# A change to a kernel

A Trainium2 kernel in Tile for eight cores. Each change is traced through the code before it is run; then its result is given, and at the end why.

## The inputs

From the reference program:

~~~python
D_MODEL = 1024
BATCH = 1
SEQ = 1024
DEPTH = 1
D_MIX = D_MODEL
D_ATTN = D_MIX // 2
D_POOL = D_MIX - D_ATTN
N_DIFF_HEADS = 4
DIFF_QK_DIM = D_ATTN // (2 * N_DIFF_HEADS)
DIFF_V_DIM = 2 * DIFF_QK_DIM
POOL_WINDOWS = (2, 4, 8, 16)
N_POOL_GROUPS = len(POOL_WINDOWS)
POOL_GROUP_DIM = D_POOL // N_POOL_GROUPS
D_IN_PROJ = 3 * D_ATTN + D_POOL
N_EXPERTS = 32
TOP_K = 4
D_FF = D_MODEL
SWIGLU_LIMIT = 7.0
SWIGLU_ALPHA = 1.702
Q_BLOCK = 128
MOE_BLOCK = 128
RMS_EPS = 1e-5
kernel_name = "hymba_style_diffattn_pool_moe_block"
_drawn_inputs = setup_float32
def setup_float32(seed: int = 0) -> dict:
    key = jax.random.key(0)
    ks = jax.random.split(key, 24)
    f32 = jnp.float32
    L = DEPTH
    def nrm(k, shape, scale):
        return jax.random.normal(k, shape, f32) * scale
    return {
        "x": nrm(ks[0], (BATCH, SEQ, D_MODEL), 1.0),
        "norm1_g": 1.0 + nrm(ks[1], (L, D_MODEL), 0.02),
        "w_in": nrm(ks[2], (L, D_MODEL, D_IN_PROJ), D_MODEL ** -0.5),
        "lambda_q1": nrm(ks[3], (L, DIFF_QK_DIM), 0.1),
        "lambda_k1": nrm(ks[4], (L, DIFF_QK_DIM), 0.1),
        "lambda_q2": nrm(ks[5], (L, DIFF_QK_DIM), 0.1),
        "lambda_k2": nrm(ks[6], (L, DIFF_QK_DIM), 0.1),
        "subln_g": 1.0 + nrm(ks[7], (L, DIFF_V_DIM), 0.02),
        "w_pool": nrm(ks[8], (L, N_POOL_GROUPS, POOL_GROUP_DIM, POOL_GROUP_DIM), POOL_GROUP_DIM ** -0.5),
        "b_pool": nrm(ks[9], (L, N_POOL_GROUPS, POOL_GROUP_DIM), 0.01),
        "pool_scale": 1.0 + nrm(ks[10], (L, D_POOL), 0.02),
        "w_out": nrm(ks[11], (L, D_MIX, D_MODEL), D_MIX ** -0.5),
        "norm2_g": 1.0 + nrm(ks[12], (L, D_MODEL), 0.02),
        "router_w": nrm(ks[13], (L, D_MODEL, N_EXPERTS), D_MODEL ** -0.5),
        "router_b": nrm(ks[14], (L, N_EXPERTS), 0.01),
        "w_gate": nrm(ks[15], (L, N_EXPERTS, D_MODEL, D_FF), D_MODEL ** -0.5),
        "b_gate": nrm(ks[16], (L, N_EXPERTS, D_FF), 0.01),
        "w_up": nrm(ks[17], (L, N_EXPERTS, D_MODEL, D_FF), D_MODEL ** -0.5),
        "b_up": nrm(ks[18], (L, N_EXPERTS, D_FF), 0.01),
        "w_down": nrm(ks[19], (L, N_EXPERTS, D_FF, D_MODEL), D_FF ** -0.5),
        "b_down": nrm(ks[20], (L, N_EXPERTS, D_MODEL), 0.01),
        "final_g": 1.0 + nrm(ks[21], (D_MODEL,), 0.02),
    }
def setup_float32(seed=0):
    import zlib
    import numpy as np
    out = dict(_drawn_inputs(seed))
    spreads = {}
    factors = {'lambda_q2': 34.365,
     'b_gate': 8.0,
     'b_up': 22.425,
     'b_down': 8.0,
     'final_g': 7.554,
     'b_pool': 2.893}
    for name, (base, spread) in spreads.items():
        noise = np.random.default_rng([zlib.crc32(name.encode()), seed]).standard_normal(out[name].shape)
        drawn = base * np.exp(spread * noise) if base else spread * noise
        out[name] = __import__('jax').numpy.asarray(drawn.astype(out[name].dtype))
    for name, factor in factors.items():
        out[name] = (out[name] * factor).astype(out[name].dtype)
    return out
def setup_inputs():
    return {k: jnp.asarray(v).astype(jnp.bfloat16) for k, v in setup_float32(0).items()}
~~~

## The kernel

This version passes the check below. Parts that the changes do not touch are left out, as marked.

~~~python
import contextlib
import ml_dtypes
import numpy as np
import concourse.bass as bass
from concourse import mybir
BF = mybir.dt.bfloat16
F32 = mybir.dt.float32
I32 = mybir.dt.int32
ALU = mybir.AluOpType
ACTF = mybir.ActivationFunctionType
AX = mybir.AxisListType
GROUPS = [list(range(8))]
CAP = 256
TRASH = 1024
NEG = -30000.0 * 1000.0
def input_shard_spec():
    every = ("core_a", "core_b", "hbm")
    four = ("core_a", "core_b")
    return {
        "w_gate": (None, every, None, None),
        "w_up": (None, every, None, None),
        "w_down": (None, every, None, None),
# ... lines 23 to 28 left out
C_ME, C_TRI, C_ONE, C_IOTA, C_PB = 0, 128, 256, 384, 640
N_COMMON = C_PB + 8 * 4 * 5
D_MO, D_M = 0, 128
N_CORE = 128 + 6 * 128
R_G1, R_G2, R_SG, R_PS, R_BP, R_BG, R_BU, N_ROWS = 0, 8, 16, 17, 18, 32, 64, 96
def _tables():
    q = np.arange(128)
    common = np.zeros((128, N_COMMON), np.float32)
    common[:, C_ME:C_ME + 128] = np.where(q[None, :] <= q[:, None], 0, NEG)
    common[:, C_TRI:C_TRI + 128] = q[:, None] <= q[None, :]
    common[:, C_ONE:C_ONE + 128] = 1
    common[:, C_IOTA:C_IOTA + 256] = np.arange(1, 257)[None]
# ... lines 41 to 46 left out
    for pid in range(8):
        par, w = pid % 2, (2, 4, 8, 16)[pid // 2]
        core[pid, :, D_MO:D_MO + 128] = np.where(2 * q[None, :] + 1 <= 2 * q[:, None] + par, 0, NEG)
        for n, (kpar, off, first) in enumerate(
            ((0, 0, 0), (1, 0, 0), (0, 256, 0), (1, 256, 0), (0, 0, 1), (1, 0, 1))
        ):
# ... lines 53 to 58 left out
def kernel(tc, ins, outs):
# ... lines 60 to 65 left out
    hbuf = nc.dram_tensor("hbuf", [1024 + 256, 1024], BF)
    es = contextlib.ExitStack()
    with es:
        cst = es.enter_context(tc.sbuf_pool(name="cst", bufs=1))
        wp = es.enter_context(tc.sbuf_pool(name="wp", bufs=7))
        mid = es.enter_context(tc.sbuf_pool(name="mid", bufs=1))
        pa_cm = tc.sbuf_pool(name="pa", bufs=1)
        pa = pa_cm.__enter__()
        def after(inst, first):
            tc.add_manual_dep(inst.ins, first.ins.name,
                              mybir.DependencyInfo(mybir.DependencyClass.Sync, mybir.DependencyReason.DATA),
                              reason="bulk loads stay behind the exchanges")
        rows = pa.tile([128, 128], BF, name="rows")
        nc.vector.memset(rows[:], 0.0)
        nc.sync.dma_start(rows[0:8, :], ins["norm1_g"][0].rearrange("(k p) -> k p", p=128))
        identt = cst.tile([128, 128], BF, name="identt")
        nc.scalar.dma_start(identt[:], t_ident[:, :])
        ident = identt[:]
        X = pa.tile([128, 8, 1024], BF, name="X", tag="X")
        W = pa.tile([128, 8, 4, 128], BF, name="W")
        xv = ins["x"][0].rearrange("(j p two) d -> two p j d", two=2, p=128)
        for e in range(2):
            for j in range(4):
                (nc.sync if j % 2 == 0 else nc.scalar).dma_start(X[:, e * 4 + j, :], xv[e, :, j, :])
        def row(r, n, src):
            nc.gpsimd.dma_start(rows[r:r + n, :], src)
        row(R_G2, 8, ins["norm2_g"][0].rearrange("(k p) -> k p", p=128))
# ... lines 93 to 97 left out
        pid = nc.partition_id()
# ... lines 99 to 103 left out
        core = cst.tile([128, N_CORE], BF, name="core")
        nc.sync.dma_start(core[:], t_core[bass.ds(pid * 128, 128), :])
        common = cst.tile([128, N_COMMON], BF, name="common")
        nc.sync.dma_start(common[:], t_common[:, :])
        ones = common[:, C_ONE:C_ONE + 128]
        lamt = cst.tile([128, 4, 64], BF, name="lamt")
        for n, key in enumerate(("lambda_q1", "lambda_k1", "lambda_q2", "lambda_k2")):
            nc.gpsimd.dma_start(lamt[:, n, :], ins[key][:, :].to_broadcast([128, 64]))
        wpool = cst.tile([128, 128], BF, name="wpool")
        nc.gpsimd.dma_start(wpool[:], ins["w_pool"][0, 0])
        xo = mid.tile([128, 1024], BF, name="xo")
# ... lines 115 to 117 left out
        g2b = mid.tile([128, 1024], BF, name="g2b")
        nc.sync.dma_start(g2b[:], ins["norm2_g"][:, :].to_broadcast([128, 1024]))
        rw = mid.tile([128, 8, 32], BF, name="rw")
        nc.sync.dma_start(rw[:], ins["router_w"][0].rearrange("(k p) e -> p k e", p=128))
        rbb = mid.tile([128, 32], BF, name="rbb")
        nc.sync.dma_start(rbb[:], ins["router_b"][:, :].to_broadcast([128, 32]))
        wout = wp.tile([128, 8, 1024], BF, name="wout", tag="w")
# ... lines 125 to 127 left out
        zero = cst.tile([128, 512], BF, name="zero")
        nc.gpsimd.memset(zero[:], 0.0)
        wts = {}
        def plan():
            for e in range(4):
                for kind in "gud":
# ... lines 134 to 138 left out
                    t = wp.tile([128, 8, 1024], BF, name=f"w{kind}{e}", tag="w")
# ... lines 140 to 144 left out
        loader = plan()
        def pieces(n, gate=None):
            for _ in range(n):
                d = next(loader, None)
                if d is not None and gate is not None:
                    after(d, gate)
        fgb = mid.tile([128, 1024], BF, name="fgb")
        nc.sync.dma_start(fgb[:], ins["final_g"][:].unsqueeze(0).to_broadcast([128, 1024]))
        bdn = mid.tile([128, 1024], BF, name="bdn")
# ... lines 154 to 158 left out
        def big(shape, dt, name):
            return ps.tile(shape, dt, name=name, tag="big", bufs=2)
        def one(shape, dt, name):
            return ps.tile(shape, dt, name=name, tag="one", bufs=3)
        mhalf = cst.tile([128, 8], F32, name="mhalf")
        nc.gpsimd.memset(mhalf[:], -0.5)
        def rsqrt(dst, src, n, inv):
            t = cst.tile([128, 8], F32, name="rs_t", bufs=3)
            nc.vector.tensor_scalar(t[:, :n], src, inv, 1e-5, ALU.mult, ALU.add)
            nc.gpsimd.tensor_tensor(dst, t[:, :n], mhalf[:, :n], ALU.pow)
        gp = one([128, 8], BF, "gp")
        nc.tensor.transpose(gp[:], rows[0:8, :], ident[0:8, 0:8])
        g1 = cst.tile([128, 8], F32, name="g1")
        nc.vector.tensor_copy(g1[:], gp[:])
        def junk():
            return pa.tile([128, 1024], BF, name="junk", tag="Em", bufs=4)
        ss = pa.tile([128, 8], F32, name="ss")
        rstd = pa.tile([128, 8], F32, name="rstd")
        hT = pa.tile([128, 2, 8, 512], BF, name="hT")
# ... lines 178 to 197 left out
        KVU = pa.tile([128, 8, 384], BF, name="KVU")
        kT = pa.tile([128, 2, 512], BF, name="kT")
# ... lines 200 to 215 left out
        q0 = pa.tile([128, 512], BF, name="q0")
        q1 = pa.tile([128, 512], BF, name="q1")
# ... lines 218 to 225 left out
        rq = pa.tile([128, 4], F32, name="rq")
        nc.vector.tensor_scalar(rq[:], rstd[:, bass.ds(par * 4, 4)], 0.125, None, ALU.mult)
        nrq = pa.tile([128, 4], F32, name="nrq")
        nc.vector.tensor_scalar(nrq[:], rq[:], -1.0, None, ALU.mult)
        lt = cst.tile([128, 2, 64], F32, name="lt")
        nc.gpsimd.tensor_tensor(lt[:, 0], lamt[:, 0], lamt[:, 1], ALU.mult)
        nc.gpsimd.tensor_tensor(lt[:, 1], lamt[:, 2], lamt[:, 3], ALU.mult)
        ls = cst.tile([128, 2], F32, name="ls")
        nc.vector.tensor_reduce(ls[:], lt[:], AX.X, ALU.add)
        le = cst.tile([128, 2], F32, name="le")
        nc.scalar.activation(le[:], ls[:], ACTF.Exp)
        nlam = cst.tile([128, 1], F32, name="nlam")
        nc.vector.scalar_tensor_tensor(nlam[:], le[:, 1:2], -0.2, le[:, 0:1], ALU.add, ALU.subtract)
        SA = pa.tile([128, 8, 64], BF, name="SA")
        SP = pa.tile([128, 8, 64], BF, name="SP")
        so = pa.tile([128, 4], F32, name="so")
        ro = pa.tile([128, 4], F32, name="ro")
        def projvu(e):
            for j2 in range(2):
                vp = one([128, 2, 256], F32, "vp")
                for jj in range(2):
                    j = 2 * j2 + jj
                    n = e * 4 + j
                    for k in range(8):
                        nc.tensor.matmul(vp[:, jj, :], hT[:, e, k, j * 128:(j + 1) * 128], W[:, k, 2:4, :],
                                         start=k == 0, stop=k == 7)
                    nc.scalar.activation(KVU[:, n, 128:384], vp[:, jj, :], ACTF.Copy, scale=rstd[:, n:n + 1])
        st = {}
        O = ps.tile([128, 4, 128], F32, name="O")
        def scores(i):
            n = (i + 1) * 128
            qs = slice(i * 128, n)
            Es = []
            for m, qm in enumerate((q0, q1)):
                S = big([128, 2, 512], F32, "S")
                for e, mask in enumerate((common[:, C_ME:C_ME + 128], core[:, D_MO:D_MO + 128])):
                    nc.tensor.matmul(S[:, e, 0:n], qm[:, qs], kT[:, e, 0:n], start=True, stop=False)
                    nc.tensor.matmul(S[:, e, qs], ident, mask, start=False, stop=True)
                mx = pa.tile([128, 1], F32, name="mx", bufs=4)
                nc.vector.tensor_reduce(mx[:], S[:, :, 0:n], AX.XY, ALU.max)
                nb = pa.tile([128, 1], F32, name="nb", bufs=4)
                nc.vector.tensor_scalar(nb[:], mx[:], nrq[:, i:i + 1], None, ALU.mult)
                Em = pa.tile([128, 2, 512], BF, name="Em", tag="Em", bufs=4)
                sm = pa.tile([128, 1], F32, name="sm", bufs=6)
                ex_ = nc.scalar.activation(Em[:, :, 0:n], S[:, :, 0:n], ACTF.Exp, bias=nb[:], scale=rq[:, i:i + 1],
                                     accum_out=sm[:])
                r = pa.tile([128, 1], F32, name="r", bufs=6)
                nc.vector.reciprocal(r[:], sm[:])
                Es.append((Em, sm, r))
            (E0, s0, r0), (E1, s1, r1) = Es
            rr = pa.tile([128, 1], F32, name="rr", bufs=4)
            nc.vector.scalar_tensor_tensor(rr[:], r1[:], s0[:], nlam[:], ALU.mult, ALU.mult)
            D = pa.tile([128, 128], BF, name="D", bufs=3)
            nc.vector.tensor_scalar(D[:], ident, rr[:], None, ALU.mult)
            st[i] = (E0, E1, D, r0)
            return ex_
        def av(i):
            n = (i + 1) * 128
            E0, E1, D, r0 = st[i]
            ATs = pa.tile([128, 2, 512], BF, name="ATs", bufs=2)
            for e in range(2):
                AT = one([128, 512], F32, "AT")
                for j in range(i + 1):
                    js = slice(j * 128, (j + 1) * 128)
                    nc.tensor.matmul(AT[:, js], E0[:, e, js], ident, start=True, stop=False)
                    nc.tensor.matmul(AT[:, js], E1[:, e, js], D[:], start=False, stop=True)
                (nc.scalar.copy if e else nc.vector.tensor_copy)(ATs[:, e, 0:n], AT[:, 0:n])
            for e in range(2):
                for j in range(i + 1):
                    nc.tensor.matmul(O[:, i, :], ATs[:, e, j * 128:(j + 1) * 128], KVU[:, e * 4 + j, 128:256],
                                     start=e == 0 and j == 0, stop=e == 1 and j == i)
            nc.scalar.activation(jo[:], O[:, i, :], ACTF.Square, scale=r0[:], accum_out=so[:, i:i + 1])
        jo = pa.tile([128, 128], BF, name="jo")
        def subln(lo, hi):
            rsqrt(ro[:, lo:hi], so[:, lo:hi], hi - lo, 1 / 128)
            OT = one([128, 4, 128], BF, "OT")
            for i in range(lo, hi):
                On = pa.tile([128, 128], BF, name="On", bufs=3)
                nc.vector.tensor_scalar(On[:], O[:, i, :], ro[:, i:i + 1], st[i][3][:], ALU.mult, ALU.mult)
                nc.tensor.transpose(OT[:, i, :], On[:], ident)
            nc.scalar.mul(SA[:, 2 * lo:2 * hi, :], OT[:, lo:hi, :].rearrange("p i (d c) -> p (i d) c", d=2), sg[:])
        def pooling():
            zp = one([128, 4, 128], F32, "zp")
            for i in range(4):
                mm = [(j, c) for j, c in ((i, 4 if i == 0 else 0), (4 + i, 5 if i == 0 else 1))]
                if i:
                    mm += [(i - 1, 2), (3 + i, 3)]
                for t, (j, c) in enumerate(mm):
                    nc.tensor.matmul(zp[:, i, :], KVU[:, j, 256:384], core[:, D_M + c * 128:D_M + (c + 1) * 128],
                                     start=t == 0, stop=t == len(mm) - 1)
            zs = pa.tile([128, 512], BF, name="zs")
            nc.vector.tensor_copy(zs[:], zp[:].rearrange("p a b -> p (a b)"))
            yp = one([128, 512], F32, "yp")
            nc.tensor.matmul(yp[:], wpool[:], zs[:], start=True, stop=True)
            nc.scalar.activation(SP[:], yp[:].rearrange("p (d c) -> p d c", d=8), ACTF.Identity,
                                 bias=pbs[:], scale=psc)
        RB = mid.tile([128, 2, 8, 64], BF, name="RB")
        scores(3)
# ... lines 324 to 326 left out
        cp = one([128, 128], BF, "cp")
        nc.tensor.transpose(cp[:], rows[:], ident)
        cols = cst.tile([128, 128], F32, name="cols")
        nc.vector.tensor_copy(cols[:], cp[:])
        bg = cols[:, R_BG:R_BG + 32]
        bu = cst.tile([128, 32], F32, name="bu")
        nc.gpsimd.tensor_scalar_add(bu[:], cols[:, R_BU:R_BU + 32], 1.0)
        sg = cst.tile([128, 1], F32, name="sg")
        nc.gpsimd.tensor_scalar_mul(sg[:], cols[:, R_SG:R_SG + 1], 0.8)
        psc = cols[:, R_PS:R_PS + 1]
        pbs = cst.tile([128, 1], F32, name="pbs")
        nc.gpsimd.tensor_tensor(pbs[:], psc, cols[:, R_BP:R_BP + 1], ALU.mult)
        av(3)
        scores(1)
        av(2)
        pooling()
        gate = scores(0)
        pieces(3, gate)
        subln(2, 4)
        av(1)
        av(0)
        subln(0, 2)
        with tc.collective(replica_groups=GROUPS, shared_outs=[RB[:]], sems=2) as cc:
            inc_p = cc.remote_dma_broadcast_einops(RB[:, 1], SP[:], remote_sem=cc.sems[0],
                                                   rearrange="R p S c -> S p R c")
            inc_a = cc.remote_dma_broadcast_einops(RB[:, 0], SA[:], remote_sem=cc.sems[1],
                                                   rearrange="R p S c -> S p R c")
            cc.wait_inc(cc.sems[0], inc_p, acquire=[RB[:, 1]])
            op = big([128, 1024], F32, "op")
            for f in (4, 5, 6, 7):
                for half in range(2):
                    hs = slice(half * 512, half * 512 + 512)
                    c = f % 4
                    nc.tensor.matmul(op[:, hs], RB[:, 1, 2 * c:2 * c + 2, :].rearrange("p r c -> p (r c)"),
                                     wout[:, f, hs], start=f == 4, stop=False)
            cc.wait_inc(cc.sems[1], inc_a, acquire=[RB[:, 0]])
        identf = cst.tile([128, 128], F32, name="identf")
        nc.gpsimd.tensor_copy(identf[:], ident)
        rwg = mid.tile([128, 8, 32], F32, name="rwg")
        nc.gpsimd.tensor_tensor(rwg[:], rw[:], cols[:, R_G2:R_G2 + 8].unsqueeze(2).to_broadcast([128, 8, 32]), ALU.mult)
        x1 = mid.tile([128, 1024], F32, name="x1")
        s2 = mid.tile([128, 2], F32, name="s2")
        x1T = pa.tile([128, 8, 128], F32, name="x1T", tag="X")
        for half in range(2):
            hs = slice(half * 512, half * 512 + 512)
            for c in range(4):
                mm = nc.tensor.matmul(op[:, hs], RB[:, 0, 2 * c:2 * c + 2, :].rearrange("p r c -> p (r c)"),
                                         wout[:, c, hs], start=False, stop=c == 3)
                if c == 0:
                    first = mm
            if half == 0:
                pieces(4, first)
            nc.vector.tensor_tensor(x1[:, hs], op[:, hs], xo[:, hs], ALU.add)
            nc.scalar.activation(junk()[:, hs], x1[:, hs], ACTF.Square, scale=1 / 32, accum_out=s2[:, half:half + 1])
            xt = one([128, 4, 128], F32, "xt")
            for k in range(4):
                nc.tensor.transpose(xt[:, k, :], x1[:, half * 512 + k * 128:half * 512 + (k + 1) * 128], identf[:])
            (nc.scalar.copy if half else nc.vector.tensor_copy)(x1T[:, half * 4:half * 4 + 4, :], xt[:])
        t2 = mid.tile([128, 1], F32, name="t2")
        nc.vector.tensor_scalar(t2[:], s2[:, 0:1], s2[:, 1:2], 1e-5, ALU.add, ALU.add)
        r2 = mid.tile([128, 1], F32, name="r2")
        nc.gpsimd.tensor_tensor(r2[:], t2[:], mhalf[:, 0:1], ALU.pow)
        h2 = mid.tile([128, 1024], BF, name="h2")
        for half in range(2):
            hs = slice(half * 512, half * 512 + 512)
            nc.vector.scalar_tensor_tensor(h2[:, hs], x1[:, hs], r2[:], g2b[:, hs], ALU.mult, ALU.mult)
        Gall = mid.tile([128, 8, 32], F32, name="Gall")
        with tc.collective(replica_groups=GROUPS, shared_outs=[hbuf[0:1024, :], Gall[:]], sems=2) as cc:
            inc_h = cc.remote_dma_broadcast_einops(hbuf[0:1024, 0:512], h2[:, 0:512], remote_sem=cc.sems[0],
                                                   repeat="R p n -> S (R p) n")
            lp = one([128, 32], F32, "lp")
            for k in range(8):
                nc.tensor.matmul(lp[:], x1T[:, k, :], rwg[:, k, :], start=k == 0, stop=k == 7)
            lg = mid.tile([128, 32], F32, name="lg")
            nc.vector.scalar_tensor_tensor(lg[:], lp[:], r2[:], rbb[:], ALU.mult, ALU.add)
            v8 = mid.tile([128, 8], F32, name="v8")
            i8 = mid.tile([128, 8], mybir.dt.uint32, name="i8")
            nc.vector.max(v8[:], lg[:])
            nc.vector.max_index(i8[:], v8[:], lg[:])
            nv = mid.tile([128, 1], F32, name="nv")
            nc.vector.tensor_scalar(nv[:], v8[:, 0:1], -1.0, None, ALU.mult)
            ex = mid.tile([128, 4], F32, name="ex")
            es_ = mid.tile([128, 1], F32, name="es_")
            nc.scalar.activation(ex[:], v8[:, 0:4], ACTF.Exp, bias=nv[:], accum_out=es_[:])
            i8f = mid.tile([128, 8], F32, name="i8f")
            nc.vector.tensor_scalar(i8f[:], i8[:], 1.0, None, ALU.add)
            er = mid.tile([128, 1], F32, name="er")
            nc.vector.reciprocal(er[:], es_[:])
            gt = mid.tile([128, 4], F32, name="gt")
            nc.vector.tensor_scalar(gt[:], ex[:], er[:], None, ALU.mult)
            G = mid.tile([128, 32], F32, name="G")
            io32 = common[:, C_IOTA:C_IOTA + 32]
            nc.vector.tensor_scalar(G[:], io32, i8f[:, 0:1], gt[:, 0:1], ALU.is_equal, ALU.mult)
            gk = mid.tile([128, 3, 32], F32, name="gk")
            for k in range(1, 4):
                nc.vector.tensor_scalar(gk[:, k - 1], io32, i8f[:, k:k + 1], gt[:, k:k + 1], ALU.is_equal, ALU.mult)
                nc.vector.tensor_tensor(G[:], G[:], gk[:, k - 1], ALU.add)
            inc_g = cc.remote_dma_broadcast_einops(Gall[:], G[:], remote_sem=cc.sems[1],
                                                   repeat="R p e -> S p R e")
            inc_h += cc.remote_dma_broadcast_einops(hbuf[0:1024, 512:1024], h2[:, 512:1024], remote_sem=cc.sems[0],
                                                    repeat="R p n -> S (R p) n")
            cc.wait_inc(cc.sems[1], inc_g, acquire=[Gall[:]])
            cc.wait_inc(cc.sems[0], inc_h, acquire=[hbuf[0:1024, :]])
        ps_cm.__exit__(None, None, None)
        pa_cm.__exit__(None, None, None)
        mo = es.enter_context(tc.sbuf_pool(name="mo", bufs=1))
        pm = es.enter_context(tc.psum_pool(name="pm", bufs=1))
        Gl = mo.tile([128, 8, 4], F32, name="Gl")
        got = nc.vector.tensor_copy(Gl[:], Gall[:, :, bass.ds(pid * 4, 4)])
        pieces(4, got)
        mask = mo.tile([128, 8, 4], BF, name="mask")
        nc.vector.tensor_scalar(mask[:], Gl[:], 0.0, None, ALU.is_gt)
        R5 = mo.tile([128, 8, 4, 5], BF, name="R5")
        nc.gpsimd.tensor_copy(R5[:].rearrange("p a b c -> p (a b c)"), common[:, C_PB:])
        nc.vector.tensor_copy(R5[:, :, :, 3], Gl[:])
        nc.vector.tensor_tensor(R5[:, :, :, 4], Gl[:], R5[:, :, :, 3], ALU.subtract)
        pp = pm.tile([128, 8, 4], F32, name="pp", tag="s", bufs=1)
        nc.tensor.matmul(pp[:], common[:, C_TRI:C_TRI + 128], mask[:], start=True, stop=False)
        for b in range(7):
            nc.tensor.matmul(pp[:, b + 1:8, :], ones, mask[:, b:b + 1, :].to_broadcast([128, 7 - b, 4]),
                             start=False, stop=b == 6)
        posm = mo.tile([128, 8, 4], F32, name="posm")
        nc.vector.tensor_tensor(posm[:], pp[:], mask[:], ALU.mult)
        ct = pm.tile([128, 4], F32, name="ct", tag="s", bufs=1)
        for b in range(8):
            nc.tensor.matmul(ct[:], ones, mask[:, b, :], start=b == 0, stop=b == 7)
        cnt = mo.tile([128, 4], I32, name="cnt")
        nc.vector.tensor_scalar(cnt[:], ct[:], 32.0, float(CAP), ALU.max, ALU.min)
        iota = common[:, C_IOTA:C_IOTA + CAP]
        toff = mo.tile([128, 2], F32, name="toff")
        nc.gpsimd.iota(toff[:], [[128, 2]], base=TRASH, channel_multiplier=1, allow_small_or_imprecise_dtypes=True)
        idxs, gsl, xgs = {}, {}, {}
        def lists(e):
            Sel = mo.tile([128, 8, CAP], BF, name="Sel", bufs=2)
            for b in range(8):
                nc.vector.tensor_scalar(Sel[:, b, :], iota, posm[:, b, e:e + 1], None, ALU.is_equal)
            lp2 = pm.tile([128, 2, 5], F32, name="lp2", tag="s", bufs=1)
            for t in range(2):
                for b in range(8):
                    pe = nc.tensor.matmul(lp2[:, t, :], Sel[:, b, t * 128:(t + 1) * 128], R5[:, b, e, :],
                                     start=b == 0, stop=b == 7)
            ls2 = mo.tile([128, 2, 5], F32, name="ls2", bufs=4)
            nc.vector.tensor_copy(ls2[:], lp2[:])
            ig = mo.tile([128, 2], I32, name="ig", bufs=4)
            nc.vector.scalar_tensor_tensor(ig[:], ls2[:, :, 1], 128.0, ls2[:, :, 0], ALU.mult, ALU.add)
            xg = []
            for t in range(2):
                g = mo.tile([128, 1024], BF, name="xg", bufs=8)
                last = nc.gpsimd.indirect_dma_start(
                    g[:], None, hbuf[:, :], bass.IndirectOffsetOnAxis(ap=ig[:, t:t + 1], axis=0))
                xg.append(g)
            xgs[e] = xg
            tv = mo.tile([128, 2], F32, name="tv", bufs=4)
            nc.vector.tensor_scalar(tv[:], ls2[:, :, 2], -1.0, 1.0, ALU.mult, ALU.add)
            isx = mo.tile([128, 2], I32, name="isx", bufs=4)
            nc.vector.tensor_tensor(tv[:], tv[:], toff[:], ALU.mult)
            dv = nc.vector.tensor_tensor(isx[:], tv[:], ig[:], ALU.add)
            gs = mo.tile([128, 2], F32, name="gs", bufs=4)
            nc.vector.tensor_tensor(gs[:], ls2[:, :, 3], ls2[:, :, 4], ALU.add)
            nc.vector.tensor_scalar(gs[:], gs[:], 1 / 1.702, None, ALU.mult)
            idxs[e] = isx
            gsl[e] = gs
            return last, pe, dv
        def xpose(e):
            xT = mo.tile([128, 8, CAP], BF, name="xT", bufs=2)
            for t in range(2):
                tp = pm.tile([128, 8, 128], BF, name="tpx", tag="tp", bufs=2)
                for k in range(8):
                    mm = nc.tensor.transpose(tp[:, k, :], xgs[e][t][:, k * 128:(k + 1) * 128], ident)
                nc.scalar.copy(xT[:, 0:4, t * 128:(t + 1) * 128], tp[:, 0:4])
                ev = nc.vector.tensor_copy(xT[:, 4:8, t * 128:(t + 1) * 128], tp[:, 4:8])
            return xT, mm, ev
        work = []
        for w in range(3):
            work.append([mo.tile([128, CAP], BF, name=f"work{w}{c}") for c in "gsu"])
            for t in work[-1]:
                nc.gpsimd.memset(t[:], 0.0)
        yTs = [mo.tile([128, 8, CAP], BF, name=f"yTs{w}") for w in range(2)]
        for t in yTs:
            nc.gpsimd.memset(t[:], 0.0)
        last, pe, dv = lists(0)
        shapes = []
        with tc.issue_after(pe.ins), tc.issue_after(dv.ins):
            for e in range(4):
                srs = []
                for eng in (nc.tensor, nc.vector, nc.scalar):
                    width = eng.value_load(cnt[0:1, e:e + 1], min_val=32, max_val=CAP)
                    sr = eng.shape_register(e)
                    eng.move_shape([sr], [[(1, width)]])
                    srs.append(sr)
                shapes.append(srs)
            last, pe, dv = lists(1)
            last, pe, dv = lists(2)
        pieces(26 - 20, last)
        xT, mm, ev = xpose(0)
        with tc.issue_after(mm.ins), tc.issue_after(ev.ins):
            lists(3)
        for e in range(4):
            sr, srv, sra = shapes[e]
            aT = mo.tile([128, 8, CAP], BF, name="aT", bufs=2)
            for f in range(8):
                fs = slice(f * 128, (f + 1) * 128)
                gu = pm.tile([128, 2, CAP], F32, name="gu", tag="gu", bufs=3)
                for a, kind in enumerate("gu"):
                    for k in range(8):
                        nc.tensor.matmul(gu[:, a, :].shape_from_register(sr), wts[e, kind][:, k, fs],
                                         xT[:, k, :].shape_from_register(sr), start=k == 0, stop=k == 7)
                gm, sl, um = work[f % 3]
                nc.vector.tensor_scalar(gm[:].shape_from_register(srv), gu[:, 0, :].shape_from_register(srv),
                                        bg[:, e * 8 + f:e * 8 + f + 1], 7.0, ALU.add, ALU.min)
                nc.scalar.activation(sl[:].shape_from_register(sra), gm[:].shape_from_register(sra), ACTF.Silu,
                                     scale=1.702)
                nc.vector.tensor_scalar(um[:].shape_from_register(srv), gu[:, 1, :].shape_from_register(srv),
                                        bu[:, e * 8 + f:e * 8 + f + 1], 8.0, ALU.add, ALU.min)
                nc.vector.scalar_tensor_tensor(aT[:, f, :], um[:], -6.0, sl[:], ALU.max, ALU.mult)
            pieces(8)
            nxt = xpose(e + 1)[0] if e < 3 else None
            yT = yTs[e % 2]
            for d in range(8):
                yp = pm.tile([128, CAP], F32, name="yp", tag="y", bufs=2)
                for f in range(8):
                    nc.tensor.matmul(yp[:].shape_from_register(sr), wts[e, "d"][:, f, d * 128:(d + 1) * 128],
                                     aT[:, f, :].shape_from_register(sr), start=f == 0, stop=f == 7)
                if d % 2:
                    nc.vector.tensor_scalar(yT[:, d, :].shape_from_register(srv), yp[:].shape_from_register(srv),
                                            1.0, None, ALU.mult)
                else:
                    nc.scalar.activation(yT[:, d, :].shape_from_register(sra), yp[:].shape_from_register(sra),
                                         ACTF.Copy)
            pieces(4)
            if e == 0:
                    Gb = mid.tile([128, 128], BF, name="Gb")
                    nc.gpsimd.memset(Gb[:], 0.0)
                    nc.gpsimd.tensor_copy(Gb[:, 0:32], G[:])
                    gT = pm.tile([128, 128], BF, name="gT", tag="tp", bufs=2)
                    nc.tensor.transpose(gT[:], Gb[:], ident)
                    gTs = mid.tile([128, 128], BF, name="gTs")
                    nc.scalar.copy(gTs[:], gT[:])
                    for half in range(2):
                        hs = slice(half * 512, half * 512 + 512)
                        bp = pm.tile([128, 512], F32, name="bp", tag="y", bufs=2)
                        nc.tensor.matmul(bp[:], gTs[:], bdn[:, hs], start=True, stop=True)
                        nc.vector.tensor_tensor(x1[:, hs], x1[:, hs], bp[:], ALU.add)
            for t in range(2):
                tp = pm.tile([128, 8, 128], BF, name="tpy", tag="tp", bufs=2)
                for d in range(8):
                    nc.tensor.transpose(tp[:, d, :], yT[:, d, t * 128:(t + 1) * 128], ident)
                yb = mo.tile([128, 1024], BF, name="yb", bufs=4)
                nc.vector.tensor_scalar(yb[:], tp[:].rearrange("p a b -> p (a b)"), gsl[e][:, t:t + 1], None, ALU.mult)
                sc = nc.gpsimd.indirect_dma_start(
                    hbuf[:, :], bass.IndirectOffsetOnAxis(ap=idxs[e][:, t:t + 1], axis=0), yb[:], None,
                    compute_op=ALU.add)
                if t:
                    tc.declare_no_dep(sc.ins, prev.ins, query=mybir.DependencyQuery.ANY, reason="disjoint rows")
                prev = sc
            xT = nxt
        fin = es.enter_context(tc.sbuf_pool(name="fin", bufs=1))
        RY = wp.tile([128, 8, 1024], BF, name="RY", tag="w")
        with tc.collective(replica_groups=GROUPS, shared_outs=[RY[:]], sems=2) as cc:
            incs = [cc.remote_dma_broadcast_einops(RY[:, :, h * 512:h * 512 + 512], hbuf[0:1024, h * 512:h * 512 + 512],
                                                   remote_sem=cc.sems[h], rearrange="R (S p) n -> S p R n")
                    for h in range(2)]
            for h in range(2):
                cc.wait_inc(cc.sems[h], incs[h], acquire=[RY[:, :, h * 512:h * 512 + 512]])
        m8 = fin.tile([128, 128], BF, name="m8")
        nc.vector.tensor_scalar(m8[:], ident, -8.0, None, ALU.mult)
        s3 = fin.tile([128, 2], F32, name="s3")
        jf = fin.tile([128, 1024], BF, name="jf")
        for half in range(2):
            hs = slice(half * 512, half * 512 + 512)
            sp = pm.tile([128, 512], F32, name="sp", tag="y", bufs=2)
            nc.tensor.matmul(sp[:], m8[:], h2[:, hs], start=True, stop=False)
            for r in range(8):
                nc.tensor.matmul(sp[:], ident, RY[:, r, hs], start=False, stop=r == 7)
            nc.vector.tensor_tensor(x1[:, hs], x1[:, hs], sp[:], ALU.add)
            nc.scalar.activation(jf[:, hs], x1[:, hs], ACTF.Square, scale=1 / 32, accum_out=s3[:, half:half + 1])
        t3 = fin.tile([128, 1], F32, name="t3")
        r3 = fin.tile([128, 1], F32, name="r3")
        nc.vector.tensor_scalar(t3[:], s3[:, 0:1], s3[:, 1:2], 1e-5, ALU.add, ALU.add)
        nc.gpsimd.tensor_tensor(r3[:], t3[:], mhalf[:, 0:1], ALU.pow)
        ob = fin.tile([128, 1024], BF, name="ob")
        nc.vector.scalar_tensor_tensor(ob[:], x1[:], r3[:], fgb[:], ALU.mult, ALU.mult)
        OA = wp.tile([128, 8, 1024], BF, name="OA", tag="w")
        ov = out[0].rearrange("(d s two) n -> two s d n", two=2, d=8)
        with tc.collective(replica_groups=GROUPS, shared_outs=[OA[:]], sems=2) as cc:
            incs = [cc.remote_dma_broadcast_einops(OA[h * 64:h * 64 + 64], ob[h * 64:h * 64 + 64],
                                                   remote_sem=cc.sems[h], repeat="R p n -> S p R n")
                    for h in range(2)]
            for h in range(2):
                cc.wait_inc(cc.sems[h], incs[h], acquire=[OA[h * 64:h * 64 + 64]])
        for h in range(2):
            (nc.scalar if h else nc.sync).dma_start(ov[h], OA[h * 64:h * 64 + 64])
~~~

## The check

Each version is built for the chip and then run in the instruction-level simulator with its race detector on. The run must end, and the outputs must be finite and agree with the reference within bounds. A version can fail by a data race, a semaphore race, a deadlock, NaN or inf, wrong values, a read of memory that it has not written, or a refusal by the build. The simulator fills memory that was never written with NaN and refuses most reads of bytes that still belong to an earlier tile. Tile gives a tile its slot at its first write; tiles of one tag take their slots in the order in which the code first writes them, while other ready work may be reordered; a deadlock over slots is found when the kernel is built. The race detector takes semaphore waits and drains, with what follows from them, as order. Queue order serves between TensorE's matmuls and transposes, except in the row-tile case below; on another engine it does not order a compute instruction's write after an earlier compute instruction's read, whatever the distance. It also counts as data races, when nothing orders them, two engines on one PSUM bank and 32-partition quadrant, reads included; two matmuls from different row tiles of one tiling mode into one bank and quadrant; and two Pool instructions in which different Q7 cores both read or both write the same 16 partitions, the cores being counted from each operand's start partition. A wait on an engine's compute instruction covers its earlier compute instructions. Most reads of SBUF or PSUM bytes last written under another tensor's name are refused, padding included.

## Change 1, to the kernel above

~~~diff
--- before.py
+++ after.py
@@ -3,6 +3,8 @@
 import numpy as np
 import concourse.bass as bass
 from concourse import mybir
+from concourse.kernels.custom_comms.operand import get_peer_info
+from concourse.libnrt import PhysicalAddress
 BF = mybir.dt.bfloat16
 F32 = mybir.dt.float32
 I32 = mybir.dt.int32
@@ -303,7 +305,7 @@
                 On = pa.tile([128, 128], BF, name="On", bufs=3)
                 nc.vector.tensor_scalar(On[:], O[:, i, :], ro[:, i:i + 1], st[i][3][:], ALU.mult, ALU.mult)
                 nc.tensor.transpose(OT[:, i, :], On[:], ident)
-            nc.scalar.mul(SA[:, 2 * lo:2 * hi, :], OT[:, lo:hi, :].rearrange("p i (d c) -> p (i d) c", d=2), sg[:])
+            return nc.scalar.mul(SA[:, 2 * lo:2 * hi, :], OT[:, lo:hi, :].rearrange("p i (d c) -> p (i d) c", d=2), sg[:])
         def pooling():
             zp = one([128, 4, 128], F32, "zp")
             for i in range(4):
@@ -342,10 +344,10 @@
         pooling()
         gate = scores(0)
         pieces(3, gate)
-        subln(2, 4)
         av(1)
         av(0)
-        subln(0, 2)
+        subln(2, 4)
+        sa = subln(0, 2)
         with tc.collective(replica_groups=GROUPS, shared_outs=[RB[:]], sems=2) as cc:
             inc_p = cc.remote_dma_broadcast_einops(RB[:, 1], SP[:], remote_sem=cc.sems[0],
                                                    rearrange="R p S c -> S p R c")
@@ -360,6 +362,7 @@
                     nc.tensor.matmul(op[:, hs], RB[:, 1, 2 * c:2 * c + 2, :].rearrange("p r c -> p (r c)"),
                                      wout[:, f, hs], start=f == 4, stop=False)
             cc.wait_inc(cc.sems[1], inc_a, acquire=[RB[:, 0]])
+        pieces(5, sa)
         identf = cst.tile([128, 128], F32, name="identf")
         nc.gpsimd.tensor_copy(identf[:], ident)
         rwg = mid.tile([128, 8, 32], F32, name="rwg")
@@ -374,8 +377,6 @@
                                          wout[:, c, hs], start=False, stop=c == 3)
                 if c == 0:
                     first = mm
-            if half == 0:
-                pieces(4, first)
             nc.vector.tensor_tensor(x1[:, hs], op[:, hs], xo[:, hs], ALU.add)
             nc.scalar.activation(junk()[:, hs], x1[:, hs], ACTF.Square, scale=1 / 32, accum_out=s2[:, half:half + 1])
             xt = one([128, 4, 128], F32, "xt")
@@ -400,27 +401,23 @@
             lg = mid.tile([128, 32], F32, name="lg")
             nc.vector.scalar_tensor_tensor(lg[:], lp[:], r2[:], rbb[:], ALU.mult, ALU.add)
             v8 = mid.tile([128, 8], F32, name="v8")
-            i8 = mid.tile([128, 8], mybir.dt.uint32, name="i8")
             nc.vector.max(v8[:], lg[:])
-            nc.vector.max_index(i8[:], v8[:], lg[:])
             nv = mid.tile([128, 1], F32, name="nv")
             nc.vector.tensor_scalar(nv[:], v8[:, 0:1], -1.0, None, ALU.mult)
-            ex = mid.tile([128, 4], F32, name="ex")
-            es_ = mid.tile([128, 1], F32, name="es_")
-            nc.scalar.activation(ex[:], v8[:, 0:4], ACTF.Exp, bias=nv[:], accum_out=es_[:])
-            i8f = mid.tile([128, 8], F32, name="i8f")
-            nc.vector.tensor_scalar(i8f[:], i8[:], 1.0, None, ALU.add)
+            ex = mid.tile([128, 32], F32, name="ex")
+            exi = nc.scalar.activation(ex[:], lg[:], ACTF.Exp, bias=nv[:])
+            nc.vector.tensor_copy(v8[:, 4:8], v8[:, 0:1].to_broadcast([128, 4]))
+            rest = mid.tile([128, 32], F32, name="rest")
+            nc.vector.match_replace(rest[:], v8[:], lg[:], -3.0e38)
+            G = mid.tile([128, 32], F32, name="G")
+            nc.vector.tensor_tensor(G[:], rest[:], lg[:], ALU.not_equal)
+            nc.vector.tensor_tensor(G[:], G[:], ex[:], ALU.mult)
             er = mid.tile([128, 1], F32, name="er")
-            nc.vector.reciprocal(er[:], es_[:])
-            gt = mid.tile([128, 4], F32, name="gt")
-            nc.vector.tensor_scalar(gt[:], ex[:], er[:], None, ALU.mult)
-            G = mid.tile([128, 32], F32, name="G")
-            io32 = common[:, C_IOTA:C_IOTA + 32]
-            nc.vector.tensor_scalar(G[:], io32, i8f[:, 0:1], gt[:, 0:1], ALU.is_equal, ALU.mult)
-            gk = mid.tile([128, 3, 32], F32, name="gk")
-            for k in range(1, 4):
-                nc.vector.tensor_scalar(gk[:, k - 1], io32, i8f[:, k:k + 1], gt[:, k:k + 1], ALU.is_equal, ALU.mult)
-                nc.vector.tensor_tensor(G[:], G[:], gk[:, k - 1], ALU.add)
+            nc.vector.tensor_reduce(er[:], G[:], AX.X, ALU.add)
+            nc.vector.reciprocal(er[:], er[:])
+            nc.vector.tensor_scalar(G[:], G[:], er[:], None, ALU.mult)
+            with tc.issue_after(exi.ins):
+                nc.scalar.activation(nv[:], nv[:], ACTF.Silu)
             inc_g = cc.remote_dma_broadcast_einops(Gall[:], G[:], remote_sem=cc.sems[1],
                                                    repeat="R p e -> S p R e")
             inc_h += cc.remote_dma_broadcast_einops(hbuf[0:1024, 512:1024], h2[:, 512:1024], remote_sem=cc.sems[0],
@@ -433,7 +430,7 @@
         pm = es.enter_context(tc.psum_pool(name="pm", bufs=1))
         Gl = mo.tile([128, 8, 4], F32, name="Gl")
         got = nc.vector.tensor_copy(Gl[:], Gall[:, :, bass.ds(pid * 4, 4)])
-        pieces(4, got)
+        pieces(2, got)
         mask = mo.tile([128, 8, 4], BF, name="mask")
         nc.vector.tensor_scalar(mask[:], Gl[:], 0.0, None, ALU.is_gt)
         R5 = mo.tile([128, 8, 4, 5], BF, name="R5")
@@ -505,22 +502,33 @@
         for t in yTs:
             nc.gpsimd.memset(t[:], 0.0)
         last, pe, dv = lists(0)
+        pieces(4, last)
         shapes = []
+        def widths(e):
+            srs = []
+            for eng in (nc.tensor, nc.vector, nc.scalar):
+                width = eng.value_load(cnt[0:1, e:e + 1], min_val=32, max_val=CAP)
+                sr = eng.shape_register(e)
+                eng.move_shape([sr], [[(1, width)]])
+                srs.append(sr)
+            shapes.append(srs)
         with tc.issue_after(pe.ins), tc.issue_after(dv.ins):
-            for e in range(4):
-                srs = []
-                for eng in (nc.tensor, nc.vector, nc.scalar):
-                    width = eng.value_load(cnt[0:1, e:e + 1], min_val=32, max_val=CAP)
-                    sr = eng.shape_register(e)
-                    eng.move_shape([sr], [[(1, width)]])
-                    srs.append(sr)
-                shapes.append(srs)
+            widths(0)
             last, pe, dv = lists(1)
+        with tc.issue_after(pe.ins), tc.issue_after(dv.ins):
+            for e in range(1, 4):
+                widths(e)
             last, pe, dv = lists(2)
-        pieces(26 - 20, last)
+        pieces(26 - 9 - 3 - 5 - 2 - 4, last)
         xT, mm, ev = xpose(0)
         with tc.issue_after(mm.ins), tc.issue_after(ev.ins):
             lists(3)
+        scat = {}
+        idx2 = []
+        for part in range(2):
+            t2_ = mo.tile([128, 2], I32, name=f"idx2{part}")
+            nc.vector.tensor_scalar(t2_[:], idxs[3][:], 2, part, ALU.mult, ALU.add)
+            idx2.append(t2_)
         for e in range(4):
             sr, srv, sra = shapes[e]
             aT = mo.tile([128, 8, CAP], BF, name="aT", bufs=2)
@@ -542,17 +550,37 @@
             pieces(8)
             nxt = xpose(e + 1)[0] if e < 3 else None
             yT = yTs[e % 2]
-            for d in range(8):
-                yp = pm.tile([128, CAP], F32, name="yp", tag="y", bufs=2)
-                for f in range(8):
-                    nc.tensor.matmul(yp[:].shape_from_register(sr), wts[e, "d"][:, f, d * 128:(d + 1) * 128],
-                                     aT[:, f, :].shape_from_register(sr), start=f == 0, stop=f == 7)
-                if d % 2:
-                    nc.vector.tensor_scalar(yT[:, d, :].shape_from_register(srv), yp[:].shape_from_register(srv),
-                                            1.0, None, ALU.mult)
-                else:
-                    nc.scalar.activation(yT[:, d, :].shape_from_register(sra), yp[:].shape_from_register(sra),
-                                         ACTF.Copy)
+            parts = 2 if e == 3 else 1
+            for part in range(parts):
+                nd = 8 // parts
+                for d in range(part * nd, part * nd + nd):
+                    yp = pm.tile([128, CAP], F32, name="yp", tag="y", bufs=2)
+                    for f in range(8):
+                        nc.tensor.matmul(yp[:].shape_from_register(sr), wts[e, "d"][:, f, d * 128:(d + 1) * 128],
+                                         aT[:, f, :].shape_from_register(sr), start=f == 0, stop=f == 7)
+                    if d % 2:
+                        nc.vector.tensor_scalar(yT[:, d, :].shape_from_register(srv), yp[:].shape_from_register(srv),
+                                                1.0, None, ALU.mult)
+                    else:
+                        nc.scalar.activation(yT[:, d, :].shape_from_register(sra), yp[:].shape_from_register(sra),
+                                             ACTF.Copy)
+                for t in range(2):
+                    tp = pm.tile([128, nd, 128], BF, name="tpy", tag="tp", bufs=2)
+                    for d in range(nd):
+                        nc.tensor.transpose(tp[:, d, :], yT[:, part * nd + d, t * 128:(t + 1) * 128], ident)
+                    yb = mo.tile([128, nd * 128], BF, name="yb", tag="yb", bufs=4)
+                    nc.vector.tensor_scalar(yb[:], tp[:].rearrange("p a b -> p (a b)"), gsl[e][:, t:t + 1], None, ALU.mult)
+                    rowv = hbuf[:, :] if parts == 1 else hbuf[:, :].rearrange("r (h c) -> (r h) c", h=2)
+                    ixs = idxs[e] if parts == 1 else idx2[part]
+                    sc = nc.gpsimd.indirect_dma_start(
+                        rowv, bass.IndirectOffsetOnAxis(ap=ixs[:, t:t + 1], axis=0), yb[:], None, compute_op=ALU.add)
+                    scat.setdefault((e, part), []).append(sc)
+                    if t:
+                        tc.declare_no_dep(sc.ins, prev.ins, query=mybir.DependencyQuery.ANY, reason="disjoint rows")
+                    prev = sc
+                    if part:
+                        for o in scat[e, 0]:
+                            tc.declare_no_dep(sc.ins, o.ins, query=mybir.DependencyQuery.ANY, reason="disjoint columns")
             pieces(4)
             if e == 0:
                     Gb = mid.tile([128, 128], BF, name="Gb")
@@ -567,25 +595,19 @@
                         bp = pm.tile([128, 512], F32, name="bp", tag="y", bufs=2)
                         nc.tensor.matmul(bp[:], gTs[:], bdn[:, hs], start=True, stop=True)
                         nc.vector.tensor_tensor(x1[:, hs], x1[:, hs], bp[:], ALU.add)
-            for t in range(2):
-                tp = pm.tile([128, 8, 128], BF, name="tpy", tag="tp", bufs=2)
-                for d in range(8):
-                    nc.tensor.transpose(tp[:, d, :], yT[:, d, t * 128:(t + 1) * 128], ident)
-                yb = mo.tile([128, 1024], BF, name="yb", bufs=4)
-                nc.vector.tensor_scalar(yb[:], tp[:].rearrange("p a b -> p (a b)"), gsl[e][:, t:t + 1], None, ALU.mult)
-                sc = nc.gpsimd.indirect_dma_start(
-                    hbuf[:, :], bass.IndirectOffsetOnAxis(ap=idxs[e][:, t:t + 1], axis=0), yb[:], None,
-                    compute_op=ALU.add)
-                if t:
-                    tc.declare_no_dep(sc.ins, prev.ins, query=mybir.DependencyQuery.ANY, reason="disjoint rows")
-                prev = sc
             xT = nxt
         fin = es.enter_context(tc.sbuf_pool(name="fin", bufs=1))
         RY = wp.tile([128, 8, 1024], BF, name="RY", tag="w")
         with tc.collective(replica_groups=GROUPS, shared_outs=[RY[:]], sems=2) as cc:
-            incs = [cc.remote_dma_broadcast_einops(RY[:, :, h * 512:h * 512 + 512], hbuf[0:1024, h * 512:h * 512 + 512],
-                                                   remote_sem=cc.sems[h], rearrange="R (S p) n -> S p R n")
-                    for h in range(2)]
+            incs = []
+            for h in range(2):
+                incs.append(cc.remote_dma_broadcast_einops(
+                    RY[:, :, h * 512:h * 512 + 512], hbuf[0:1024, h * 512:h * 512 + 512],
+                    remote_sem=cc.sems[h], rearrange="R (S p) n -> S p R n"))
+                if h == 0:
+                    send = nc.cur_bb.bb.instructions[-1]
+                    for o in scat[3, 1]:
+                        tc.declare_no_dep(send, o.ins, query=mybir.DependencyQuery.ANY, reason="disjoint columns")
             for h in range(2):
                 cc.wait_inc(cc.sems[h], incs[h], acquire=[RY[:, :, h * 512:h * 512 + 512]])
         m8 = fin.tile([128, 128], BF, name="m8")
@@ -608,11 +630,20 @@
         nc.vector.scalar_tensor_tensor(ob[:], x1[:], r3[:], fgb[:], ALU.mult, ALU.mult)
         OA = wp.tile([128, 8, 1024], BF, name="OA", tag="w")
         ov = out[0].rearrange("(d s two) n -> two s d n", two=2, d=8)
-        with tc.collective(replica_groups=GROUPS, shared_outs=[OA[:]], sems=2) as cc:
-            incs = [cc.remote_dma_broadcast_einops(OA[h * 64:h * 64 + 64], ob[h * 64:h * 64 + 64],
-                                                   remote_sem=cc.sems[h], repeat="R p n -> S p R n")
-                    for h in range(2)]
-            for h in range(2):
-                cc.wait_inc(cc.sems[h], incs[h], acquire=[OA[h * 64:h * 64 + 64]])
-        for h in range(2):
-            (nc.scalar if h else nc.sync).dma_start(ov[h], OA[h * 64:h * 64 + 64])
+        with tc.collective(replica_groups=GROUPS, shared_outs=[OA[:]], sems=1) as cc:
+            for arm in tc.SwitchCoreId([mybir.EngineType.Pool], n=128):
+                base = arm.logical - arm.logical % 8
+                chip = {pa.to_logical() - base: pa
+                        for pa in (PhysicalAddress(arm.pa.node_id, arm.pa.rid, p) for p in range(8))}
+                peers = [get_peer_info(chip[r], chip[0]) for r in range(1, 8)]
+                rank = arm.logical - base
+                if rank == 0:
+                    cc.wait_entry_barrier(synchronizes=[OA[:]])
+                    nc.gpsimd.tensor_copy(OA[:, 0, :], ob[:])
+                    cc.wait_inc(cc.sems[0], sum(p.peer_dma_mask.bit_count() for p in peers), acquire=[OA[:]])
+                    for h in range(2):
+                        nc.gpsimd.dma_start(ov[h], OA[h * 64:h * 64 + 64])
+                else:
+                    peer = peers[rank - 1]
+                    cc.remote_dma(OA[:, rank, :], ob[:], remote_sem=cc.sems[0], pid=peer.peer_pid,
+                                  routing_id=peer.peer_routing_id, dma_engine_mask=peer.peer_dma_mask)
~~~

### Trace

1. Hunks, in order.
- Imports `get_peer_info` and `PhysicalAddress`.
- `subln` returns its last ACT instruction, which writes `SA`.
- `subln(2, 4)` moves behind `av(1)` and `av(0)`. Touched: bank `O`, tag "one", tags "r" and "On".
- `pieces(5, sa)` is new after the RB exchange; `pieces(4, first)` goes.
- Router: `max_index` and the one-hot loop become `match_replace`, a mask and a row sum. Touched: `v8`, `ex`, `rest`, `G`, `er`, `nv`.
- `pieces(2, got)`, `pieces(4, last)`, and the count 26-9-3-5-2-4. Touched: tag "w".
- `widths(e)`: expert 0 before `lists(1)`, experts 1 to 3 after it.
- `idx2`, two int32 [128,2] tiles.
- Expert 3's down projection, transposes and scatters split into column halves. Touched: tags "tp", "y", "yb", and `hbuf`. The bias block now follows the scatters.
- The first RY send drops its edges to `scat[3, 1]`.
- The final exchange goes to rank 0 only, on Pool. Touched: `OA`, `ob`, one semaphore, `out`.

2. The `subln` move and "r" slots. `r = pa.tile([128, 1], F32, name="r", bufs=6)` is made twice per `scores`. Numbering: scores(3) has r#0 and r#1, scores(2) #2 and #3 (its call is in left-out lines, but `av(2)` reads `st[2]`), scores(1) #4 and #5, scores(0) #6 and #7. `st[i][3]` holds the even ones; `subln` reads them. After the change, `On` for i=3 reads r#0 and `O[:, 3, :]`, behind `av(0)`, whose Square on ACT reads the same bank with `scale=r0[:]`, which is r#6.
Question: does r#6 need r#0's slot? If so there is a cycle: r#6 waits for the release of r#0, that waits for `On`, that waits through bank `O` for `av(0)`, and that waits for r#6. The odd tiles settle it. r#1 is last read by `rr` of scores(3) and r#3 by `rr` of scores(2), both before scores(0). Slots come from a pool of free ones, not by fixed rotation. At r#6 the live tiles are #0, #2, #4 and perhaps #5, so two of the six are free or will be without any help from `subln`. r#7 finds another. No cycle follows from free slots; a strict rotation would have closed one.

3. Other tags in that region. Four `On` tiles on three slots: the fourth waits for the transpose of the first, into an `OT` that takes one of three "one" banks after the four `AT` tiles, each freed by its copy. `subln(2, 4)` ends by reading its `OT`, which frees it. `D` has three slots and four tiles; the fourth needs only `av(3)`. `O` is 4×128×4 = 2048 bytes, one bank. The Trainium skill (PSUM) says a `first_mm` matmul clears the bank's written bits, not data; each `av(i)` group closes before the next opens, so finished columns stay readable. `SA[:, 4:8]` and `SA[:, 0:4]` are both written before the sends.

4. Loader counts. Before: 3+4+4 printed, and the later `26 - 20` implies 9 in left-out lines. Now: 9+3+5+2+4+3 = 26 at the same point after `lists(2)`. The pieces come earlier or later within that total, never past 26. Gates `sa`, `got` and `last` all precede their loads in the code. The old `first` is set and unused. `plan` is left out, so slots per piece cannot be shown; the total in front of the expert loop is unchanged.

5. Router. `max` gives eight sorted values. `nv` takes -v8[0]. `tensor_copy(v8[:, 4:8], v8[:, 0:1]...)` writes columns disjoint from its source, making v0,v1,v2,v3,v0,v0,v0,v0. `match_replace` turns the matched elements of `lg` into -3.0e38 in `rest`.
Question: do four repeats of v0 hit a further element? Only where another logit equals v0 exactly, and there it would be a top value too. `not_equal` gives 1 at four places; times `ex = exp(lg - v0)`, at most 1; the sum is at least 1, so the reciprocal is finite. This equals the old softmax over four. All are fp32 SBUF operands on DVE, or ACT for Exp. `G` and `er` in place are elementwise and same-shape.

6. `nc.scalar.activation(nv[:], nv[:], ACTF.Silu)` overwrites the bias that `exi` reads, on the same engine. Queue order does not order a write after a read there. `issue_after(exi.ins)` is a NoSync edge only. The write-after-read is nevertheless a tracked dependency of `nv`, from which a semaphore comes; the NoSync edge is in addition. No later instruction reads `nv`. A replaced edge would be a race, but nothing printed shows replacement.

7. `widths`. With `lists(0)`'s `pe` and `dv` as anchors, expert 0's loads on TensorE and VectorE issue; with `lists(1)`'s, those of experts 1 to 3. `shapes` is appended in order 0,1,2,3. `cnt` is written long before. The register count is unchanged.

8. `idx2`. `idxs[3]` exists after `lists(3)`. 2·idx+part: a trash row 1024+255 gives 2558 or 2559, inside the 2560 rows of `"r (h c) -> (r h) c"`. Values below 2^24 are exact. SBUF: two tiny tiles are added, while `gk` (384 bytes), `i8`, `i8f`, `gt` and `es_` go and `ex` and `rest` add 240 bytes; the total shrinks.

9. Split scatter. Expert 3, part 0: d=0..3, `tp` [128,4,128] bf16 is 1024 bytes in a 2 KiB "tp" slot, `yb` [128,512] in a slot sized for 1024 columns. The transposes write exactly what the DVE scale reads. Part 1: d=4..7, `tp[:, d, :]` with d=0..3 reads `yT[:, 4 + d]`. Old columns of `yTs[1]` beyond expert 3's width are finite and go to trash rows with gate 0. For e<3, nd=8 reproduces the old code.
Question: the Trainium skill (DMA) warns that accumulating DMAs on the same bytes lose additions; are the undeclared pairs disjoint? Part 0 touches rows 2r, bytes of columns 0..511; part 1 rows 2r+1. t=0 and t=1 hold different tokens, and trash rows are 1024+p+128t. Disjoint. Against expert 2's scatters no edge is removed, so the waits stay.

10. RY send. `send` for h=0 reads columns 0:512; only `scat[3, 1]`, columns 512:1024, is exempted. Edges to `scat[3, 0]` and experts 0 to 2 remain. If the last instruction in the block is not the whole send, extra edges remain on the others, which only delays it. h=1 keeps every edge.

11. Bias block. It uses "tp" and "y" after the scatter transposes; `x1` and `G` have no other user there. `pieces(4)` after the scatters only shifts issue.

12. Final exchange. `pa` in the comprehension is local to it. Ranks 1 to 7 each send `ob` to `OA[:, rank, :]` on rank 0 with their own mask; rank 0 waits for the sum of the same masks' bit counts. One wait for the full total on one semaphore: no partial value is waited for. That each masked engine adds 1 agrees with the Trainium skill's account that every participating engine's last descriptor posts a +1.
Who writes slot 0? `nc.gpsimd.tensor_copy(OA[:, 0, :], ob[:])`, SBUF to SBUF, legal on Pool, behind `wait_entry_barrier`. The store DMAs read all of `OA` behind `wait_inc(..., acquire=[OA[:]])`, and their read of the copy is a tracked dependency. Layout: token d·128+2s+h comes from `OA[h*64+s, d]`, as before.
Question: `out` is written on rank 0 alone; is that enough? Lines defining `out` and its placement are left out, so this stays open.

13. Weighing. The slot cycle of step 2 was the likeliest deadlock and closes on early-released odd `r` tiles. The riskiest new access is the early h=0 send against expert 3's second scatters, closed by `idx2` being 2·idx+1, which keeps those writes in columns 512:1024. What remains is the unseen handling of `out` on other ranks and the `nv` overwrite. No printed line leads to a failure; the forecast is a pass.

Verdict before the run: it passes the check (chance of passing: 66 in 100).

### Result

The version passed the check.

## Why change 1 passed

A near version read memory that it had not written, or went out of bounds:

~~~text
concourse.bass_interp.WorkerFailure: Worker process crashed during simulation: 2 (exit code 1), 3 (exit code 1), 4 (exit code 1), 5 (exit code 1), 6 (exit code 1), 7 (exit code 1)
Worker 2 raised RuntimeError: Attempt to read data for sbuf tensor OA_2569 (id: 224) accessed memory that's potentially conflicting with
- wg2_1462 (line 141, id: 193)
(The other workers' errors are in this exception's `raised`, and on stderr.)
~~~

From that version to this one:

~~~diff
--- before.py
+++ after.py
@@ -642,8 +642,8 @@
                     nc.gpsimd.tensor_copy(OA[:, 0, :], ob[:])
                     cc.wait_inc(cc.sems[0], sum(p.peer_dma_mask.bit_count() for p in peers), acquire=[OA[:]])
+                    for h in range(2):
+                        nc.gpsimd.dma_start(ov[h], OA[h * 64:h * 64 + 64])
                 else:
                     peer = peers[rank - 1]
                     cc.remote_dma(OA[:, rank, :], ob[:], remote_sem=cc.sems[0], pid=peer.peer_pid,
                                   routing_id=peer.peer_routing_id, dma_engine_mask=peer.peer_dma_mask)
-        for h in range(2):
-            (nc.scalar if h else nc.sync).dma_start(ov[h], OA[h * 64:h * 64 + 64])
~~~

The place most likely to break is who may read `OA`. Before the change, `remote_dma_broadcast_einops` pushed `ob` to every core, so each core's `OA` was full and each could store it. Now `cc.remote_dma(OA[:, rank, :], ob[:], ...)` sends from ranks 1 to 7 to rank 0 only; on those ranks nothing writes the local `OA`.

The near version stored `OA` after the arms, on every core. The message shows worker 2 reading `OA` where bytes belong to `wg2`: the two share tag "w", and no write under the name `OA` had replaced the older weights. Six workers, 2 to 7, are listed as crashed; workers 1 and 8 are not, and the message does not say why. The message does not name the instruction, but the store is the only line that reads `OA`, and the only lines that differ are the store's.

This version puts `nc.gpsimd.dma_start(ov[h], ...)` inside `if rank == 0`. There `nc.gpsimd.tensor_copy(OA[:, 0, :], ob[:])` writes slot 0 and seven sends write slots 1 to 7. `cc.wait_inc(..., acquire=[OA[:]])` executes nothing itself; it makes this arm's later reads of `OA` wait for the announced total. The rule is the checker's: most reads of bytes last written under another tensor's name are refused; the code shows who writes `OA`.

On a chip. No chip run of this version is shown, and a pass in the simulator leaves that open.

The trace in hindsight. The forecast was right. Step 12 decided it: slot 0 by `tensor_copy`, slots 1 to 7 by sends, stores behind `acquire=[OA[:]]`. Step 12 did not say that ranks 1 to 7 never have `OA` written locally, so the point the near version broke was left unstated; step 13 named the `hbuf` send as riskiest instead.

The pass settles step 12's open question, since `out` stored on rank 0 alone satisfies the check, and step 13's doubt about `nv`, at least in the simulator. Step 12's one increment per masked engine was an inference; the run bears out that the announced total fits. Step 2 leaned on free-slot allocation, and its scores(2) on left-out lines.

To carry over. When a broadcast to all cores becomes a gather to one and nothing else writes the receive buffer on the other cores, check that every later read of it sits in the arm of the core that receives it, because on the other cores the slot can still hold an earlier tile of that tag.
